# A change to a kernel

A Trainium2 kernel in raw Bass. Each change is traced through the code before it is run; then its result is given, and at the end why.

## The inputs

From the reference program:

~~~python
D_MODEL = 1024
BATCH = 1
SEQ = 2048
DEPTH = 1
CHUNK = 64
N_MIXERS = 2
N_POOL_LAYERS = (DEPTH + N_MIXERS - 1) // N_MIXERS
N_GLA_LAYERS = DEPTH // N_MIXERS
POOL_WIDTH = D_MODEL
POOL_WINDOWS = (2, 4, 8, 16)
POOL_GROUPS = len(POOL_WINDOWS)
POOL_GROUP_DIM = POOL_WIDTH // POOL_GROUPS
GLA_HEADS = 4
GLA_KEY_WIDTH = D_MODEL // 2
GLA_VALUE_WIDTH = D_MODEL
GLA_HEAD_K = GLA_KEY_WIDTH // GLA_HEADS
GLA_HEAD_V = GLA_VALUE_WIDTH // GLA_HEADS
GLA_GATE_RANK = 16
GLA_GATE_NORMALIZER = 16.0
GLA_IN_WIDTH = 2 * GLA_KEY_WIDTH + 2 * GLA_VALUE_WIDTH + GLA_GATE_RANK
RMS_EPS = 1e-6
GRID_W = 64
NA_W = D_MODEL // 2
NA_HEAD_DIM = 64
NA_HEADS = NA_W // NA_HEAD_DIM
NA_KH = 8
NA_KW = 16
ML_W = D_MODEL // 2
ML_HEADS = 4
ML_HEAD_DIM = ML_W // ML_HEADS
MIX_W = NA_W + ML_W
ML_CHUNK = 64
CONV_W = 5
EPS = 1e-6
IN_SPLITS = (NA_W,) * 4 + (ML_W,) * 5 + (ML_HEADS,) * 4
IN_W = 4 * NA_W + 5 * ML_W + 4 * ML_HEADS
_drawn_inputs = setup_inputs
def setup_inputs(seed=0):
    out = dict(first_inputs(seed))
    for name, value in second_inputs(seed + 1).items():
        if name != "x":
            out[name + "_2"] = value
    return out
def setup_inputs(seed=0):
    import zlib
    import numpy as np
    out = dict(_drawn_inputs(seed))
    spreads = {}
    factors = {'norm_w': 3.917,
     'pool_group_b': 5.295,
     'final_norm_w': 2.858,
     'b_ada_2': 4.042,
     'norm_w_2': 2.854,
     'conv_b_2': 64.0,
     'rpb_2': 8.0,
     'ml_norm_w_2': 3.64}
    for name, (base, spread) in spreads.items():
        noise = np.random.default_rng([zlib.crc32(name.encode()), seed]).standard_normal(out[name].shape)
        drawn = base * np.exp(spread * noise) if base else spread * noise
        out[name] = __import__('jax').numpy.asarray(drawn.astype(out[name].dtype))
    for name, factor in factors.items():
        out[name] = (out[name] * factor).astype(out[name].dtype)
    return out
~~~

## The kernel

This version passes the check below. Parts that the changes do not touch are left out, as marked.

~~~python
from contextlib import ExitStack
import concourse.bass as bass
from concourse import mybir
F32 = mybir.dt.float32
F32R = mybir.dt.float32r
ALU = mybir.AluOpType
ACT = mybir.ActivationFunctionType
P = 128
S = 2048
D = 1024
KT = D // P
NT = S // P
TB = 4
# ... lines 14 to 45 left out
    def sem(self, name, step=1, kind="engine"):
# ... lines 47 to 56 left out
    def dsem(self, name, kind="queue"):
        return self.sem(name, 16, kind)
    def dsems(self, name, n, kind="queue"):
# ... lines 60 to 70 left out
    def at(self, name, kb, shape, dt=F32):
        self.uid += 1
        return self.nc.alloc_sbuf_tensor_at(f"{name}_{self.uid}", list(shape), dt, offset=BASE + int(kb * 1024))
# ... lines 74 to 109 left out
class Norm:
    def __init__(self, k, hT, ident, mhalf, pairs):
        self.k, self.hT, self.ident, self.mhalf = k, hT, ident, mhalf
        self.tp = [pairs[m % 2 if m < 4 else 0] for m in range(NT)]
        early = [k.at(f"xe{i}", 96 + 4 * i, [P, D]) for i in range(4)]
        late = [k.at(f"xl{i}", (198, 202, 168)[i], [P, D]) for i in range(3)]
        self.x = [early[m % 4] if m < 12 else late[m % 3] for m in range(NT)]
        self.junk = [k.at("je", 112, [P, D]), k.at("jl", 172, [P, D])]
        self.st = k.at("nst", 206.78125, [P, NT, 3])
# ... lines 119 to 122 left out
    def load(self, e, w, m, place_read=None):
        if 4 <= m < 12:
            w.wait_ge(*self.turned.ge(2 * (m - 4) + 2))
        if m == 14:
            w.wait_ge(*place_read)
        if m == 15:
            w.wait_ge(*self.turned.ge(2 * 12 + 2))
        s, _ = self.x_in[m]
        e.dma_start(self.x[m][:], self.k.io["x"][0][m * P:(m + 1) * P, :]).then_inc(*s.inc())
    def square(self, e, w, m, place_read):
# ... lines 133 to 137 left out
        e.activation(self.junk[m >= 12][:], self.x[m][:], ACT.Square, accum_out=self.st[:, m, 0:1]).then_inc(*self.ssq.inc())
# ... lines 139 to 147 left out
    def stat(self, e, w, m):
        w.wait_ge(*self.ssq.ge(m + 1))
        e.tensor_scalar(self.st[:, m, 1:2], self.st[:, m, 0:1], 1.0 / D, EPS, ALU.mult, ALU.add).then_inc(*self.mean.inc())
# ... lines 151 to 160 left out
    def power(self, e, w, m):
        w.wait_ge(*self.mean.ge(m + 1))
        e.tensor_tensor(self.st[:, m, 2:3], self.st[:, m, 1:2], self.mhalf[:], ALU.pow).then_inc(*self.rstd.inc())
# ... lines 164 to 171 left out
class Mixer:
    def __init__(self, k, hT, banks, norm):
# ... lines 174 to 204 left out
        self.cols = [x for g in range(4) for x in (g * 256, g * 256 + P, D + g * 256, D + g * 256 + P)]
        self.order = [(4 * g + a, tb) for g in range(4) for tb in range(TB) for a in ((0, 1, 2, 3) if g else (2, 3, 0, 1))]
        self.rank = {u: u + 2 * KT if u < 2 else u + 2 * KT - 2 for u in range(16)}
        self.at = {x: n for n, x in enumerate(self.order)}
        self.bank = [n % 4 if n < 16 else (n - 16) % 5 for n in range(64)]
        self.pg = [banks[b] for b in self.bank]
        self.before = [max((p for p in range(n) if self.bank[p] == self.bank[n]), default=None) for n in range(64)]
# ... lines 212 to 231 left out
    def sp(self, e, out):
# ... lines 233 to 238 left out
        def gate_weights(g):
            w.wait_ge(*self.wp_full.ge(4 * g + 4))
            e.dma_start(self.rawg[:], self.win[:, :, D + g * 256:D + g * 256 + 256]).then_inc(*self.rawg_in.inc())
# ... lines 242 to 267 left out
        norm.load(e, w, 0)
        norm.load(e, w, 1)
        e.dma_start(self.nw[:], io["norm_w"][0].rearrange("(j p) -> p j", p=P), allow_slow_non_contiguous=True).then_inc(*self.nw_in.inc())
        e.dma_start(self.rawg[:, :, 0:P], self.win[:, :, D:D + P]).then_inc(*self.rawg_in.inc())
        e.dma_start(self.rawg[:, :, P:2 * P], self.win[:, :, D + P:D + 2 * P]).then_inc(*self.rawg2_in.inc())
        norm.load(e, w, 2)
        norm.load(e, w, 3)
        u_weights(0)
        group_w(0)
        for m in range(4, 8):
            norm.load(e, w, m)
# ... lines 279 to 281 left out
        for n, (u, tb) in enumerate(self.order):
            g, a = u // 4, u % 4
            if n < 8:
                norm.load(e, w, 8 + n, self.wp_full.ge(4))
# ... lines 286 to 300 left out
    def act(self, e, out):
# ... lines 302 to 314 left out
        def first_unit(a):
            w.wait_ge(*(self.rawg_in, self.rawg2_in)[a].ge(1))
            w.wait_ge(*self.nw_in.ge(1))
            for x in range(KT):
                e.activation(self.wu[2 + a][:, 0, x], self.rawg[:, x, a * P:(a + 1) * P], ACT.Copy,
                             scale=self.nw[:, x:x + 1]).then_inc(*self.w_hi.inc())
# ... lines 321 to 680 left out
class FirstOut:
    BANKS = (3, 4, 0, 1, 2, 5)
    def __init__(self, k, banks, mixer, ident, mhalf):
        self.k, self.mixer, self.ident, self.mhalf = k, mixer, ident, mhalf
        self.wv = k.io["pool_out_w"][0].rearrange("(k p) n -> p k n", p=P)
        self.pg, self.tp = [banks[i] for i in self.BANKS], banks[6:8]
        self.ws = [k.at(f"ws{i}", 32 * i, [P, 2, 4, D], F32R) for i in range(2)]
        self.ys = [k.at(f"ys{i}", 64 + 32 * i, [P, 2, KT, W], F32R) for i in range(2)]
        self.hr, self.xr = [k.at(f"hr{i}", 128 + 4 * i, [P, D]) for i in range(4)], k.at("xr", 144, [P, D])
        self.h1r = [k.at(f"h1{i}", 148 + 4 * i, [P, D]) for i in range(2)]
        self.A, self.B, self.fw, self.nw = k.at("A", 156, [P, D]), k.at("B", 168, [P, D]), k.at("fw", 172, [P, D]), k.at("onw", 184.25, [P, D])
        self.raw = [k.at(f"oraw{i}", 160 + 2 * i, [P, W]) for i in range(4)]
        self.tr = [k.at(f"tr{i}", 176 + 4 * i, [P, KT, P]) for i in range(2)]
        self.st = k.at("ost", 204, [P, NT, 6])
        self.raw_in, self.x_in, self.row_in = k.dsems("oraw_in", 4), k.dsem("ox_in"), k.dsem("row_in")
        self.hi, self.lo, self.full, self.added, self.scale = k.sem("o_hi"), k.sem("o_lo"), k.sem("o_full"), k.sem("added"), k.sem("scale")
# ... lines 697 to 704 left out
        self.before = {m: m - 5 for m in range(5, NT)}
    def split_to(self, n):
# ... lines 707 to 710 left out
        return self.ws[a // 4][:, 0, a % 4, sl], self.ws[a // 4][:, 1, a % 4, sl]
    def bank(self, m, c):
        return self.pg[(2 * m + c) % 6]
    def load(self, e, w, n):
        kind, a, b = self.jobs[n]
        if n >= 4:
            w.wait_ge(*self.lo.ge(n - 3))
        else:
            w.wait_ge(*self.mixer.w_lo.ge(30))
        if kind == "y":
            self.mixer.stored(w, b, a)
            src = self.k.yT[b * P:(b + 1) * P, a * W:(a + 1) * W]
        else:
            src = self.wv[:, a, b * W:(b + 1) * W]
        e.dma_start(self.raw[n % 4][:], src).then_inc(*self.raw_in[n % 4].inc())
# ... lines 726 to 739 left out
    def ahead_sp(self, e, w, n):
        for j in self.ahead[n]:
            self.load(e, w, j)
# ... lines 743 to 748 left out
    def sp(self, e, proj, gw):
        k, io, mixer = self.k, self.k.io, self.mixer
        w = Waits(e)
        def residual(m):
            if m:
                w.wait_ge(*self.added.ge(2 * m))
            e.dma_start(self.xr[:], io["x"][0][m * P:(m + 1) * P, :]).then_inc(*self.x_in.inc())
        w.wait_ge(*mixer.full.ge(64))
        residual(0)
        e.dma_start(self.A[:], k.mod[0, D:2 * D].partition_broadcast(P)).then_inc(*self.row_in.inc())
# ... lines 759 to 761 left out
        for n in self.later[0]:
            self.load(e, w, n)
        e.dma_start(self.B[:], k.mod[0, 0:D].partition_broadcast(P)).then_inc(*self.row_in.inc())
        e.dma_start(self.fw[:], io["final_norm_w"].partition_broadcast(P)).then_inc(*self.row_in.inc())
        for m in range(1, NT):
            for n in self.later[m]:
                self.load(e, w, n)
# ... lines 769 to 786 left out
    def turn_act(self, e, w, m):
        if m >= 2:
            w.wait_ge(*self.t_st[m % 2].ge(m // 2))
        elif m == 0:
            w.wait_ge(*self.scale.ge(1))
# ... lines 792 to 822 left out
    def add(self, e, w, m):
        for c in range(2):
# ... lines 825 to 829 left out
            e.tensor_tensor(self.hr[m % 4][:, sl], self.bank(m, c), self.xr[:, sl], ALU.add).then_inc(*self.added.inc())
    def average(self, e, w, m):
        w.wait_ge(*self.ssq.ge(m + 1))
        e.tensor_scalar(self.st[:, m, 1:2], self.st[:, m, 0:1], 1.0 / D, EPS, ALU.mult, ALU.add).then_inc(*self.mean.inc())
    def norm(self, e, w, m):
        w.wait_ge(*self.rstd.ge(m + 1))
        w.wait_ge(*self.row_in.ge(4))
        e.scalar_tensor_tensor(out=self.h1r[m % 2][:], in0=self.hr[m % 4][:], scalar=self.st[:, m, 2:3], in1=self.fw[:],
                               op0=ALU.mult, op1=ALU.mult).then_inc(*self.normed.inc())
    def average2(self, e, w, m):
        w.wait_ge(*self.ssq2.ge(m + 1))
        e.tensor_scalar(self.st[:, m, 4:5], self.st[:, m, 3:4], 1.0 / D, EPS, ALU.mult, ALU.add).then_inc(*self.mean2.inc())
    def modulate(self, e, w, m):
        w.wait_ge(*self.rstd2.ge(m + 1))
        w.wait_ge(*self.scale.ge(1))
        w.wait_ge(*self.normed.ge(m + 1))
        e.scalar_tensor_tensor(out=self.hr[m % 4][:], in0=self.h1r[m % 2][:], scalar=self.st[:, m, 5:6], in1=self.A[:],
                               op0=ALU.mult, op1=ALU.mult).then_inc(*self.scale.inc())
        w.wait_ge(*self.scale.last())
# ... lines 849 to 857 left out
    def dve(self, e, proj, gw):
        w = Waits(e)
        for m in range(NT):
            for n in self.later[m]:
                self.split_low(e, w, n)
            if m == 1:
                w.wait_ge(*self.row_in.ge(4))
                e.scalar_tensor_tensor(out=self.A[:], in0=self.A[:], scalar=1.0, in1=self.nw[:], op0=ALU.add, op1=ALU.mult).then_inc(*self.scale.inc())
# ... lines 866 to 883 left out
    def power(self, e, w, m):
        w.wait_ge(*self.mean.ge(m + 1))
        e.tensor_tensor(self.st[:, m, 2:3], self.st[:, m, 1:2], self.mhalf[:], ALU.pow).then_inc(*self.rstd.inc())
    def power2(self, e, w, m):
        w.wait_ge(*self.mean2.ge(m + 1))
        e.tensor_tensor(self.st[:, m, 5:6], self.st[:, m, 4:5], self.mhalf[:], ALU.pow).then_inc(*self.rstd2.inc())
# ... lines 890 to 926 left out
    def pe(self, e):
        mixer = self.mixer
        w = Waits(e)
        for m in range(NT):
# ... lines 931 to 941 left out
            for x in range(KT):
                w.wait_ge(*self.lo.ge(self.job[("y", m // 4, x)] + 1))
                w.wait_ge(*self.lo.ge(self.job[("w", x, 1)] + 1))
                for c in range(2):
                    sl = slice(c * W, (c + 1) * W)
                    t = mm3(e, self.bank(m, c), y[:, 0, x, o:o + P], y[:, 1, x, o:o + P],
                            self.ws[x // 4][:, 0, x % 4, sl], self.ws[x // 4][:, 1, x % 4, sl], x == 0, x == KT - 1)
# ... lines 949 to 952 left out
class GatedWeights:
    def __init__(self, k, out):
# ... lines 955 to 958 left out
        self.row = k.at("grow", 200, [P, D])
        self.row_in, self.raw_in, self.st = k.dsem("grow_in"), k.dsems("gw_in", 2), k.dsems("gw_st", 2, "pool")
# ... lines 961 to 966 left out
    def sp(self, e, w, m):
        k = self.k
        if m == 3:
# ... lines 970 to 972 left out
            e.dma_start(self.row[:], k.mod[0, 2 * D:3 * D].partition_broadcast(P)).then_inc(*self.row_in.inc())
# ... lines 974 to 1004 left out
PLAN = [("nz", 0), ("nz", 1), ("nz", 2), ("mk", 0), ("mk", 1), ("mk", 2), ("mk", 3), ("mq", 0), ("mq", 1), ("mq", 2),
# ... lines 1006 to 1008 left out
class Proj:
    FIRST = 5
    SLOT = (0, 1, 2, 3, 4, 0, 1, 2, 3, 0, 1, 2, 3, 4, 0, 1, 2, 3, 4, 0, 1, 2, 3, 4)
    BANKS = (0, 1, 2, 5, 3, 4, 6, 7)
    def __init__(self, k, banks, out, gw):
# ... lines 1014 to 1020 left out
        self.st = [k.at(f"st{i}", 184 + 2 * i, [P, W]) for i in range(2)]
# ... lines 1022 to 1035 left out
        work = [(PLAN[u][0], u, tb) for tb in range(TB) for u in range(self.FIRST)] + [("gates", 0, tb) for tb in range(TB)]
        for u in range(self.FIRST, len(PLAN)):
            name, j = PLAN[u]
            if name in ROW_BLOCKS:
                work += [(name, u, m) for m in range(NT) if j == 0]
            else:
                work += [(name, u, tb) for tb in range(TB)]
        self.work = work
        self.freed = {}
        for n, (name, u, tb) in enumerate(work):
# ... lines 1046 to 1049 left out
        self.prior = {u: max((x for x in range(u) if self.SLOT[x] == self.SLOT[u]), default=None) for u in range(len(PLAN))}
        jobs = [("h", 0, 0), ("h", 0, 1), ("h", 0, 2), ("h", 0, 3), ("w", 0)]
        self.early = {12: (0, 2), 13: (2, 4), 14: (4, 5)}
        self.ahead, self.after, nu = {}, {}, 5
        for n, (name, u, tb) in enumerate(work):
# ... lines 1055 to 1070 left out
            self.after[n] = (first, len(jobs))
# ... lines 1072 to 1076 left out
        for n, (name, u, tb) in enumerate(work):
# ... lines 1078 to 1083 left out
        for n, (name, u, tb) in enumerate(work):
# ... lines 1085 to 1088 left out
        self.mo0 = next(n for n, x in enumerate(work) if x[0] == "mo")
        self.row0 = [next(n for n, y in enumerate(work) if y[0] == x) for x in ROW_BLOCKS]
        self.mv0 = next(n for n, x in enumerate(work) if x[0] == "mv")
        self.g0 = g0 = self.mv0 - 1
        self.place = [n % 8 if n < g0 else (g0 + (n - g0) % 5) % 8 for n in range(len(work))]
# ... lines 1094 to 1100 left out
    def stored(self, i):
        return sum(1 for x in range(i % 2, i + 1, 2) if self.work[self.users[x]][0] != "nv")
    def v_stored(self, i):
        return sum((4, 6)[self.work[self.users[x]][2] % 2] for x in range(i % 2, i + 1, 2) if self.work[self.users[x]][0] == "nv")
    def stored_all(self, w, name):
        last = max(n for n, x in enumerate(self.work) if x[0] == name)
# ... lines 1107 to 1133 left out
    def load(self, e, w, n):
        j = self.jobs[n]
        if j[0] == "gates" or n in self.passing:
            return
        i = self.rawn[n]
        if i >= 2:
            w.wait_ge(*self.lo.ge(next(x for x, y in self.rawn.items() if y == i - 2) + 1))
        else:
            w.wait_ge(*self.out.lo.ge(48))
        r = self.raw[i % 2]
        if j[0] == "h":
            for m in range(4 * j[1], 4 * j[1] + 4):
                w.wait_ge(*self.out.t_st[m % 2].ge(m // 2 + 1))
            dst = r[:].rearrange("p k c -> p (k c)").rearrange("p (a t) -> p a t", a=2)
            src = self.hsrc[:, 2 * j[2]:2 * j[2] + 2, j[1] * W:(j[1] + 1) * W]
# ... lines 1149 to 1154 stand in the diff
            w.wait_ge(*self.lo.ge(self.job[("h", 1, x)] + 1))
        for m in range(4 * tb, 4 * tb + 4):
            w.wait_ge(*self.out.t_st[m % 2].ge(m // 2 + 1))
        src = self.hsrc[:, 2 * x:2 * x + 2, tb * W:(tb + 1) * W]
        e.dma_start(self.hraw[tb - 1][x][:], src).then_inc(*self.out.raw_in[x].inc())
    def split_high(self, e, w, n):
# ... lines 1161 to 1196 left out
    def early_sp(self, e, w, m):
        for n in range(*self.early.get(m, (0, 0))):
            self.load(e, w, n)
        if m == 15:
            self.load(e, w, self.job[("w", 1)])
# ... lines 1202 to 1214 left out
    def sp(self, e, fast, states):
        k, io, out, work = self.k, self.k.io, self.out, self.work
        w = Waits(e)
        for n, (name, u, m) in enumerate(work):
            for x in range(*self.ahead[n]):
                if x != self.job[("w", 1)]:
                    self.load(e, w, x)
# ... lines 1222 to 1228 left out
                for i in range(2):
                    w.wait_ge(*out.t_st[i].ge(8))
                e.dma_start(self.br[:], io["b_in_2"][0, 6 * W:7 * W].partition_broadcast(P)).then_inc(*self.row_in.inc())
                e.dma_start(self.wgr[:], self.win[:, :, 36 * P:36 * P + 16]).then_inc(*self.wg_in.inc())
            for x, b in ((1, 2), (2, 7)):
                if n + 4 == self.row0[x]:
# ... lines 1235 to 1242 stand in the diff
        left, right = (2 if tb == 0 else 0), (W + 2 if tb == 3 else W)
        o0 = tb * W - 2 + left
        w.wait_ge(*self.conv_step.ge(5 * i + 5))
        e.activation(ca[:, left:right], ca[:, left:right], ACT.Silu).then_inc(*self.conv_out.inc())
        w.wait_ge(*self.conv_out.last())
        e.dma_start(self.k.s[name][j * P:(j + 1) * P, o0:o0 + right - left], ca[:, left:right]).then_inc(*self.ca_st[i % 2].inc())
    def values_store(self, e, w, n):
        k, m, i = self.k, self.work[n][2], self.stage[n]
# ... lines 1251 to 1273 left out
    def act(self, e, fast, states):
# ... lines 1275 to 1277 left out
        for n, (name, u, tb) in enumerate(self.work):
# ... lines 1279 to 1322 left out
            for x in range(*self.after[n]):
# ... lines 1324 to 1328 left out
    def dve(self, e, fast, states):
# ... lines 1330 to 1332 left out
        for n, (name, u, tb) in enumerate(self.work):
# ... lines 1334 to 1377 left out
            for x in range(*self.after[n]):
# ... lines 1379 to 1381 left out
    def pool(self, e, fast, states):
# ... lines 1383 to 1385 left out
        for n, (name, u, tb) in enumerate(self.work):
# ... lines 1387 to 1407 left out
    def read_out(self, w, n):
        name = self.work[n][0]
# ... lines 1410 to 1413 left out
        elif name == "gates":
            w.wait_ge(*self.gsum.ge(self.work[n][2] + 1))
        else:
            w.wait_ge(*self.evac.ge(self.evac_at[n]))
    def pe(self, e, states):
# ... lines 1419 to 1421 left out
        for n, (name, u, tb) in enumerate(self.work):
# ... lines 1423 to 1453 left out
class Fast:
    N, ND, OUTS, SLOTS = 84, 6, 48, 10
# ... lines 1456 to 1464 left out
    def __init__(self, k, proj, states):
        self.k, self.proj, self.states = k, proj, states
        self.ws = k.dram("wsum", (3, 3, KT // 2 * P, 2, P))
# ... lines 1468 to 1482 left out
        nw = len(proj.work)
        self.nw = nw
        last = proj.place[nw - 5:]
        self.pp, self.pq, self.pr = [proj.banks[b] for b in last[0:2]], [proj.banks[b] for b in last[2:4]], proj.banks[last[4]]
# ... lines 1487 to 1501 left out
        for j in range(self.N):
# ... lines 1503 to 1505 left out
        self.at = {14 * (o // 8) + self.OUT_AT[o % 8][0]: o for o in range(self.OUTS)}
# ... lines 1507 to 1563 left out
    def sums(self, n):
        if n < 9:
            b, x = divmod(n, 3)
            return self.ws[b, x], self.columns(b, (0, 0, 1)[x], 0), self.columns(b, (1, 0, 1)[x], 1)
# ... lines 1568 to 1597 left out
    def weights_load(self, e, w, j):
# ... lines 1599 to 1604 left out
        src = self.ws[self.BLOCKS.index(name), self.ADDED.index(i), :, j0 // 2, :].rearrange("(k p) c -> p k c", p=P)
# ... lines 1606 to 1617 left out
    def weights_high(self, e, w, j):
# ... lines 1619 to 1627 left out
        e.activation(self.t[j % self.SLOTS][:, 0], self.weights_source(j), ACT.Copy, scale=-1.0 if i in (6, 7) else 1.0).then_inc(*self.t_hi.inc())
# ... lines 1629 to 1710 left out
    def sp(self, e, att):
# ... lines 1712 to 1718 left out
        for j in range(self.N):
            n, p = divmod(j, 14)
            if j + self.SLOTS < self.N:
# ... lines 1722 to 1733 left out
                    self.tokens_load(e, w, 1, i)
            att.early_sp(e, w, j)
    def act(self, e, att):
        w = Waits(e)
        self.weights_high(e, w, 4)
        for j in range(self.N):
# ... lines 1740 to 1746 stand in the diff
                w.wait_ge(*self.proj.row_step.ge(48))
                w.wait_ge(*self.o_z.ge(self.z_at[8 * (j // 14) - 1]))
                e.activation(self.part[q][:], self.pp[q], ACT.Copy).then_inc(*self.copied.inc())
            elif j in self.at:
                self.high(e, w, self.at[j])
            if j in self.late_x:
                self.tokens_high(e, w, *self.late_x[j])
    def high(self, e, w, o):
# ... lines 1755 to 1762 left out
        if name == "mz":
            e.activation(hi[:], lo[:] if o % 8 >= 4 else ps, ACT.Silu, bias=self.bias(o)).then_inc(*self.o_hi.inc())
            w.wait_ge(*self.o_hi.last())
            e.activation(hi[:], hi[:], ACT.Copy, scale=self.proj.mw[:, j:j + 1]).then_inc(*self.o_mul.inc())
# ... lines 1767 to 1802 left out
    def dve(self, e, att):
        w = Waits(e)
        self.weights_sum(e, w, 5)
        for j in range(self.N):
            n, p = divmod(j, 14)
            i, q = self.SEQ[p]
# ... lines 1809 to 1815 stand in the diff
                pass
            elif i == 2:
                w.wait_ge(*self.full.ge(j + 1))
                w.wait_ge(*self.copied.ge(2 * n + q + 1))
                e.tensor_tensor(part[:], self.pq[q], part[:], ALU.subtract).then_inc(*self.w_out.inc())
            elif i == 1:
                w.wait_ge(*self.full.ge(j + 1))
                w.wait_ge(*self.w_out.ge(4 * n + q + 1))
                e.tensor_tensor(part[:], self.pr, part[:], ALU.add).then_inc(*self.w_out.inc())
            elif self.at[j] % 8 < 4:
# ... lines 1826 to 1833 stand in the diff
                self.weights_sum(e, w, j + 6)
            if j - 1 in self.late_x:
                self.tokens_low(e, w, *self.late_x[j - 1])
            if j == 37:
                self.tokens_difference(e, w, 1)
        self.low(e, w, self.OUTS - 1)
# ... lines 1840 to 1850 left out
            e.dma_start(k.s[name + "h"][rows, ts], hi[:]).then_inc(*self.o_st[o % 3].inc())
            e.dma_start(k.s[name + "l"][rows, ts], lo[:]).then_inc(*self.o_st[o % 3].inc())
    def pool(self, e, att):
        w = Waits(e)
        for j in range(self.N):
            for o in (self.at.get(j - 1), self.at.get(j - 2)):
# ... lines 1857 to 1864 stand in the diff
        w = Waits(e)
# ... lines 1866 to 1872 stand in the diff
            elif i == 5:
                w.wait_ge(*self.o_z.ge(self.z_at[8 * n - 4 + q]))
            elif i == 2:
                w.wait_ge(*self.o_z.ge(self.z_at[8 * n - 2 + q]))
            elif i == 1:
                if q == 0 and n == 0:
# ... lines 1879 to 1893 left out
            ps = self.pr if i == 1 else (self.pp if i in (5, 3, 6) else self.pq)[q]
# ... lines 1895 to 1903 left out
    return "top" if i == 0 else "bot" if i == 7 else "mid"
class Attention:
    NP = 64
    def __init__(self, k, proj, fast, states, ident):
        self.k, self.proj, self.fast, self.states, self.ident = k, proj, fast, states, ident
        two = lambda name, a, b, shape, dt=F32: [k.at(f"{name}{i}", x, shape, dt) for i, x in enumerate((a, b))]
# ... lines 1910 to 1922 stand in the diff
        self.hd_in, self.z_in, self.vm_in, self.tab_in = k.dsems("hd_in", 2), k.dsems("z_in", 2), k.dsems("vm_in", 2), k.dsems("tab_in", 2)
        self.v_in, self.hd_0 = k.dsems("v_in", 4), k.dsem("hd_0")
        self.blocked, self.s_full, self.s_out = k.sem("blocked"), k.sem("as_full"), k.sem("s_out")
        self.raised, self.inverse, self.scaled = k.sem("raised"), k.sem("inverse"), k.sem("scaled")
        self.pt_full, self.pt_act, self.pt_dve = k.sem("pt_full"), k.sem("pt_act"), k.sem("pt_dve")
        self.o_full, self.o_out = k.sem("o_full"), k.sem("o_out")
# ... lines 1929 to 1931 left out
        self.due = {p: [] for p in range(self.NP + 3)}
# ... lines 1933 to 1942 left out
    def load(self, e, w, hp, j):
        k, b = self.k, hp % 2
        rows = slice(hp * P, (hp + 1) * P)
        if j[0] == "q":
            if hp >= 2:
                w.wait_ge(*self.s_full.ge(16 * (hp - 1)))
            cols = slice(j[2] * W, (j[2] + 1) * W)
            src = k.s[("nqh", "nql", "nkh", "nkl")[j[1]]][rows, cols]
            e.dma_start(self.hd[b][:, j[1], cols].bitcast(F32), src).then_inc(*(self.hd_in[b] if hp or j[2] else self.hd_0).inc())
        elif j[0] == "z":
            if hp >= 2:
                w.wait_ge(*self.o_out.ge(16 * (hp - 1)))
            cols = slice(j[1] * S // 2, (j[1] + 1) * S // 2)
            e.dma_start(self.zr[b][:, cols], k.s["nz"][rows, cols]).then_inc(*self.z_in[b].inc())
        elif j[0] == "v":
            if hp >= 2:
                w.wait_ge(*self.o_full.ge(16 * (hp - 1)))
            g = slice(4 * j[1], 4 * j[1] + 4)
            e.dma_start(self.vm[b][:, g], k.VM[hp, :, g]).then_inc(*self.vm_in[b].inc())
        else:
            if hp >= 2:
                w.wait_ge(*self.s_out.ge(32 * (hp - 1)))
                w.wait_ge(*self.blocked.ge(self.MASKS * (hp - 1)))
            r, y0 = slice(32 * j[1], 32 * j[1] + 32), 4 - j[1]
            for a in range(2):
                e.dma_start(self.tab[b][r, :, a, :],
                            k.Z[a, 2 * hp:2 * hp + 2, :, y0 * 40:(y0 + 12) * 40].rearrange("h c y -> c h y")).then_inc(*self.tab_in[b].inc())
    def values(self, e, w, p):
# ... lines 1971 to 1975 left out
        e.dma_start(self.vr[p % 4][0:32 * nb, :], src).then_inc(*self.v_in[p % 4].inc())
    def early_sp(self, e, w, m):
        proj, fast = self.proj, self.fast
        if m in (72, 74):
            fast.stored(w, 32)
            w.wait_ge(*fast.full.ge(m))
            for j in self.jobs:
                if j[0] == "q" and j[2] < 2 and j[1] // 2 == (m - 72) // 2:
                    self.load(e, w, 0, j)
        if m == 74:
            fast.weighed(w)
            for j in self.jobs:
                if j[0] == "t":
                    self.load(e, w, 0, j)
            fast.stored(w, 40)
            for j in self.jobs:
                if j[0] == "q" and j[2] >= 2:
                    self.load(e, w, 0, j)
        if m == 78:
# ... lines 1995 to 1997 left out
            for x in range(2):
                for j in self.jobs:
                    if j[0] == "vz"[x]:
                        self.load(e, w, 0, j)
# ... lines 2002 to 2004 left out
    def sp(self, e, w, tail):
        proj, states = self.proj, self.states
        w.wait_ge(*self.fast.full.ge(self.fast.N))
# ... lines 2008 to 2014 left out
        for p in range(self.NP + 3):
            if p + 2 < self.NP:
                self.values(e, w, p + 2)
            for hp, j in self.due[p]:
                self.load(e, w, hp, j)
            tail.early_sp(e, w, p)
    def first_pe(self, e, w):
        self.scores(e, w, 0)
        self.scores(e, w, 1)
    def first_dve(self, e, w):
        self.lower(e, w, 0)
        self.lower(e, w, 1)
# ... lines 2027 to 2034 stand in the diff
            w.wait_ge(*self.s_out.ge(n + 1))
            if n >= 8:
                w.wait_ge(*self.pt_full.ge(n - 7))
            e.activation(self.pr[n % 8][:, 0:N], self.sr[n % 4][:, 0:N], ACT.Exp, bias=self.st[:, n, 0:1], scale=-1.0,
                         accum_out=self.st[:, n, 1:2]).then_inc(*self.raised.inc())
    def act(self, e, w, tail):
        for p in range(self.NP + 3):
            if 2 <= p < self.NP:
                self.raise_e(e, w, p)
            q = p - 2
            if 0 <= q < self.NP:
                n, N = 2 * q + 1, (self.blocks(q) + 1) * P
# ... lines 2047 to 2051 left out
                e.activation(self.ptr[n % 4][:, 0:N], self.pT[1][:, 0:N], ACT.Copy).then_inc(*self.pt_act.inc())
            tail.early_act(e, w, p)
            q = p - 3
            if 0 <= q < self.NP and q % 2:
# ... lines 2056 to 2058 left out
    def lower(self, e, w, p):
# ... lines 2060 to 2062 left out
        N = nk * 40
# ... lines 2064 to 2068 left out
        for hh in range(2):
# ... lines 2070 to 2073 left out
            e.tensor_tensor_reduce(out=self.sr[n % 4][:, 0:N], in0=self.pS[n % 4][:, 0:N], in1=tab[:, hh, a, 40 * u0:40 * u0 + N],
                                   scale=-0.125, scalar=3.0e38, op0=ALU.add, op1=ALU.min,
                                   accum_out=self.st[:, n, 0:1]).then_inc(*self.s_out.inc())
    def invert(self, e, w, q):
        w.wait_ge(*self.raised.ge(2 * q + 2))
        e.reciprocal(self.st[:, 2 * q:2 * q + 2, 2], self.st[:, 2 * q:2 * q + 2, 1]).then_inc(*self.inverse.inc())
# ... lines 2080 to 2086 stand in the diff
            tail.between_dve(e, w, p)
            q = p - 2
            if 0 <= q < self.NP:
                n, N = 2 * q, (self.blocks(q) + 1) * P
                if q == 0:
                    self.fast.stored(w, self.fast.OUTS - 1)
# ... lines 2093 to 2095 left out
                e.tensor_copy(self.ptr[n % 4][:, 0:N], self.pT[0][:, 0:N]).then_inc(*self.pt_dve.inc())
            q = p - 3
            if 0 <= q < self.NP:
# ... lines 2099 to 2129 left out
    def scale(self, e, w, q):
        N = self.window(q)[1] * 40
        w.wait_ge(*self.inverse.ge(q + 1))
        w.wait_ge(*self.blocked.last())
        nb = self.blocks(q)
        for n in (2 * q, 2 * q + 1):
            rows = self.pr[n % 8][:, 0:N].rearrange("p (b c) -> p b c", b=nb)
            e.tensor_scalar(rows[:, :, 0:P], rows[:, :, 0:P], self.st[:, n, 2:3], 1.0, ALU.mult, ALU.mult).then_inc(*self.scaled.inc())
            e.tensor_scalar(self.er[n % 8][:, 0:32 * nb].rearrange("p (b c) -> p b c", b=nb), rows[:, :, P:160], self.st[:, n, 2:3], 1.0,
                            ALU.mult, ALU.mult).then_inc(*self.scaled.inc())
    def pool(self, e, w, tail):
# ... lines 2141 to 2147 stand in the diff
        hp, i, a = self.pairs[p]
        ks, nk = self.window(p)
        k0, N = (0, 24)[a], nk * 40
        b = self.hd[hp % 2]
        if hp == 0:
            w.wait_ge(*self.hd_0.ge(4))
# ... lines 2154 to 2161 left out
        for x, (q, kk) in enumerate(((0, 2), (0, 3), (1, 2))):
            for hh in range(2):
                r = slice(64 * hh, 64 * hh + 64)
                keys = b[r, kk, :].rearrange("p (r c) -> p r c", c=64)[:, ks:ks + nk, k0:k0 + 40]
                t = e.matmul(self.pS[(2 * p + hh) % 4][:, 0:N], b[r, q, (2 * i + a) * P:(2 * i + a + 1) * P], keys,
                             start=x == 0, stop=x == 2)
        t.then_inc(*self.s_full.inc())
    def pe(self, e, w, tail):
        for p in range(self.NP + 3):
            if 1 <= p and p + 1 < self.NP:
                self.scores(e, w, p + 1)
            q = p - 2
            if 0 <= q < self.NP:
# ... lines 2175 to 2177 left out
                for x in range(2):
                    n = 2 * q + x
                    probs = self.pr[n % 8]
# ... lines 2181 to 2187 left out
            if 0 <= q < self.NP:
# ... lines 2189 to 2196 left out
                for j in range(nb + 1):
                    for hh in range(2):
                        d = slice(64 * hh, 64 * hh + 64)
                        r = slice(0, P) if j < nb else slice(0, 32 * nb)
                        v = self.vm[hp % 2][:, g0 + j, a, d] if j < nb else self.vr[q % 4][r, d]
# ... lines 2202 to 2204 left out
class Gates:
# ... lines 2206 to 2222 left out
    def act(self, e, w, step):
        X, L = self.X, self.L
        if step == 1:
# ... lines 2226 to 2228 left out
            e.activation(X["em"][:], X["w"][:], ACT.Exp, scale=-1.0).then_inc(*self.pre.inc())
# ... lines 2230 to 2285 left out
            e.tensor_tensor(X["I"][:], X["nN"][:], X["b"][:], ALU.subtract).then_inc(*v.inc())
# ... lines 2287 to 2327 left out
class States:
# ... lines 2329 to 2343 left out
    def at(self, s):
        return (NT - 1 - s, 1, s) if s < NT else (s - NT, 0, s - 1)
# ... lines 2346 to 2389 left out
    def act(self, e, w, n):
        self.g.act(e, w, n - self.g0)
        s = n - self.s0
        if 0 <= s < NT:
# ... lines 2394 to 2397 left out
            e.activation(self.kT[:].rearrange("p h d -> p (h d)"), self.pT, ACT.Copy, scale=P ** -0.5).then_inc(*self.kt_out.inc())
# ... lines 2399 to 2460 left out
            else:
                w.wait_ge(*self.g.v.ge(Gates.DONE))
            for h in range(4):
                t = e.transpose(self.pT[:, h * P:(h + 1) * P], self.kC[:, h, :], self.ident[:])
            t.then_inc(*self.turned.inc())
class Tail:
# ... lines 2467 to 2476 stand in the diff
        self.CC = at2("CC", 176, 96, [P, 2, 4, P + 1])
        self.eb = [at2("eb0", 32, 34, [P, 4, P]), at2("eb1", 8, 10, [P, 4, P])]
# ... lines 2479 to 2485 stand in the diff
        b = att.last
        self.pX, self.pB, self.pA = b[2], b[4], b[7]
        assert att.numbers[1] == att.numbers[0] + 1
        self.pN = k.spread(att.numbers[0], 2)
        self.po = [b[3], b[5], b[6]]
        d2 = lambda name: k.dsems(name, 2)
# ... lines 2492 to 2503 left out
    def early_sp(self, e, w, p):
        k, att = self.k, self.att
        for x in self.due.get(p, ()):
# ... lines 2507 to 2510 left out
            for y in range(2):
                e.dma_start(self.ws[x][:, y].bitcast(F32), k.wg[y, x]).then_inc(*self.w_in.inc())
# ... lines 2513 to 2552 left out
    def early_pool(self, e, w, p):
        if p == 22:
            for d in range(2):
                s = 1 if d == 0 else -1
                e.memset(self.mask[:, d, :], 0.0).then_inc(*self.const.inc())
                w.wait_ge(*self.const.last())
                e.affine_select(out=self.mask[:, d, :], in_=self.mask[:, d, :], compare_op=ALU.is_ge, fill=NEG, base=0,
                                pattern=[[s, P]], channel_multiplier=-s).then_inc(*self.const.inc())
            e.memset(self.mhalf[:], -0.5).then_inc(*self.const.inc())
# ... lines 2562 to 2566 left out
        if p == 64:
# ... lines 2568 to 2570 left out
            self.invert(e, w, 0)
# ... lines 2572 to 2628 left out
    def x_load(self, e, w, m):
# ... lines 2630 to 2633 left out
        e.dma_start(self.xr[m % 2][:], self.k.h[m * P:(m + 1) * P, :]).then_inc(*self.x_in[m % 2].inc())
# ... lines 2635 to 2643 left out
    def mask_in(self, e, w, c, d):
# ... lines 2645 to 2647 left out
        e.tensor_tensor(self.eb[c % 2][d][:], self.nb[c % 2][:, d], self.mask[:, d:d + 1, :].to_broadcast([P, 4, P]),
# ... lines 2649 to 2744 left out
    def invert(self, e, w, c):
        w.wait_ge(*self.mom.ge(9 * c + 9))
        e.tensor_tensor(self.rs[:, c, :], self.rs[:, c, :], self.mhalf[:], ALU.pow).then_inc(*self.power.inc())
        w.wait_ge(*self.power.last())
        e.tensor_tensor(self.mb[:, c, :], self.mv[:, c, :, 0], self.rs[:, c, :], ALU.mult).then_inc(*self.power.inc())
        w.wait_ge(*self.power.last())
        e.tensor_scalar(self.mb[:, c, :], self.mb[:, c, :], -1.0, 1.0, ALU.mult, ALU.mult).then_inc(*self.power.inc())
    def normalise(self, e, w, c):
        b = self.hb[c % 2]
        w.wait_ge(*self.power.ge(3 * c + 3))
        for h in range(4):
            e.activation(b[:, h, :], b[:, h, :], ACT.Identity, bias=self.mb[:, c, h:h + 1], scale=self.rs[:, c, h:h + 1]).then_inc(*self.normal.inc())
# ... lines 2757 to 2790 left out
    def product_n(self, e, w, m, c):
# ... lines 2792 to 2799 left out
        for x in range(4):
            mm3(e, self.po[n % 3], hi[:, x], lo[:, x], self.ws[x][:, 0, sl], self.ws[x][:, 1, sl], x == 0, False)
    def product_m(self, e, w, m, c):
        n, sl = 2 * m + c, slice(c * W, (c + 1) * W)
        w.wait_ge(*self.m_lo.ge(m + 1))
        for x in range(4):
            t = mm3(e, self.po[n % 3], self.ym[:, 0, x], self.ym[:, 1, x], self.ws[4 + x][:, 0, sl], self.ws[4 + x][:, 1, sl], False, x == 3)
        t.then_inc(*self.full.inc())
    def add(self, e, w, m, c):
# ... lines 2809 to 2813 left out
        e.tensor_tensor(self.hr[m % 4][:, sl], self.po[n % 3], self.xr[m % 2][:, sl], ALU.add).then_inc(*self.added.inc())
    def square(self, e, w, m):
        w.wait_ge(*self.added.ge(2 * m + 2))
        w.wait_ge(*self.ssq.last())
        e.activation(self.junk[:], self.hr[m % 4][:], ACT.Square, accum_out=self.st[:, m, 0:1]).then_inc(*self.ssq.inc())
    def average(self, e, w, m):
        w.wait_ge(*self.ssq.ge(m + 1))
        e.tensor_scalar(self.st[:, m, 1:2], self.st[:, m, 0:1], 1.0 / D, EPS, ALU.mult, ALU.add).then_inc(*self.mean.inc())
    def root(self, e, w, m):
        w.wait_ge(*self.mean.ge(m + 1))
        e.tensor_tensor(self.st[:, m, 2:3], self.st[:, m, 1:2], self.mhalf[:, 0:1], ALU.pow).then_inc(*self.rstd.inc())
    def norm(self, e, w, m):
# ... lines 2826 to 2828 left out
        e.scalar_tensor_tensor(out=hr[:], in0=hr[:], scalar=self.st[:, m, 2:3], in1=self.fw[:], op0=ALU.mult, op1=ALU.mult).then_inc(*self.normed.inc())
    def sp(self, e, w):
        att = self.att
# ... lines 2832 to 2843 left out
        e.dma_start(self.fw[:], self.k.io["final_norm_w_2"].partition_broadcast(P)).then_inc(*self.row_in.inc())
# ... lines 2845 to 2906 left out
    def pool(self, e, w):
        w.wait_ge(*self.att.o_full.ge(64))
        e.memset(self.v1[1][:, :, P:P + 1], 1.0).then_inc(*self.const.inc())
        for r in range(NT + 1):
# ... lines 2911 to 2915 left out
            if 1 <= r < NT:
                self.gate(e, w, r)
                self.invert(e, w, r)
        self.root(e, w, NT - 1)
    def pe(self, e, w):
        att = self.att
# ... lines 2922 to 2939 left out
def whole(k):
    k.gates_out = [k.at(n, 204.75 + 0.5 * i, [P, 8, NT]) for i, n in enumerate(("wT", "uT", "eT", "mpB", "dcB"))]
    with ExitStack() as ctx:
# ... lines 2943 to 2945 left out
        ident, mhalf = k.at("ident", 207.3125, [P, P]), k.at("mhalf", 206.75, [P, 1])
        const = k.sem("const")
        first = len(k.used)
        norm = Norm(k, hT, ident, mhalf, ((banks[4], banks[7]), (banks[5], banks[6])))
        mixer = Mixer(k, hT, banks, norm)
        over = [x for x in k.used[first:] if x not in (mixer.full, mixer.y_step)]
        out = FirstOut(k, banks, mixer, ident, mhalf)
# ... lines 2953 to 2956 left out
        with k.nc.Block() as block:
# ... lines 2958 to 2966 left out
            def pool(e):
                w = Waits(e)
                make_identity(e, ident, const)
                e.memset(mhalf[:], -0.5).then_inc(*const.inc())
# ... lines 2971 to 3023 left out
def program(nc, io, out):
    k = Kernel(nc, io, out)
    k.yT = k.dram("yT", (D, S))
    k.mod = k.dram("mod", (1, 3 * D))
    k.h = k.dram("h", (S, D))
    k.hT2 = k.dram("hT2", (D, S))
# ... lines 3030 to 3036 left out
    k.wg = k.dram("wg", (2, KT, P, D))
# ... lines 3038 to 3047 left out
def kernel(**inputs):
# ... lines 3049 to 3053 left out
    for name in _INS:
        a = np.ascontiguousarray(inputs[name])
        arrays[f"in_{name}"] = a
        io[name] = nc.dram_tensor(f"in_{name}", a.shape, mybir.dt.from_np(a.dtype), kind="ExternalInput").ap()
    out = nc.dram_tensor("out", (1, S, D), F32, kind="ExternalOutput").ap()
# ... lines 3059 to 3061 left out
~~~

## The check

Each version is built for the chip and then run in the instruction-level simulator with its race detector on. The run must end, and the outputs must be finite and agree with the reference within bounds. A version can fail by a data race, a semaphore race, a deadlock, NaN or inf, wrong values, a read of memory that it has not written, or a refusal by the build. The simulator fills memory that was never written with NaN and refuses most reads of bytes that still belong to an earlier tile.

## Change 1, to the kernel above

~~~diff
--- before.py
+++ after.py
@@ -1149,6 +1149,9 @@
         else:
             dst, src = r[:], self.win[:, :, self.cols[j[1]]:self.cols[j[1]] + P]
         e.dma_start(dst, src).then_inc(*self.raw_in[i % 2].inc())
+    def loads_at(self, n):
+        at = self.row0[0] + 12
+        return [y for y in ([n] if n < at else range(at, at + 3) if n == at else [n + 2]) if y < len(self.work)]
     def pass_load(self, e, w, tb, x):
         w.wait_ge(*self.out.full.ge(NT))
         if tb == 2:
@@ -1235,8 +1238,9 @@
                     w.wait_ge(*self.row_step.ge(NT * x))
                     e.dma_start(self.br[:], io["b_in_2"][0, b * W:(b + 1) * W].partition_broadcast(P)).then_inc(*self.row_in.inc())
             states.sp(e, w, n + 1)
-            for x in range(*self.after[n]):
-                self.load(e, w, x)
+            for y in self.loads_at(n):
+                for x in range(*self.after[y]):
+                    self.load(e, w, x)
     def conv_end(self, e, w, n):
         name, u, tb = self.work[n]
         i, j, ca = self.convs[n], PLAN[u][1], self.ca[self.convs[n] % 2]
@@ -1740,7 +1744,7 @@
             i, q = self.SEQ[j % 14]
             if j + 5 < self.N:
                 self.weights_high(e, w, j + 5)
-            if j == self.N - 2:
+            if j == self.N - 4:
                 att.first_act(e, w)
             if i == 5:
                 w.wait_ge(*self.full.ge(j + 1))
@@ -1809,7 +1813,7 @@
             before = self.at.get(j - 1)
             if before is not None and before % 8 >= 4:
                 self.low(e, w, before)
-            if j == self.N - 2:
+            if j == self.N - 4:
                 att.first_dve(e, w)
             part = self.part[q]
             if i == 5:
@@ -1826,8 +1830,8 @@
                 self.low(e, w, self.at[j])
             else:
                 self.summed(e, w, self.at[j])
-            if j == self.N - 2:
-                att.invert(e, w, 0)
+            if self.N - 3 <= j < self.N - 1:
+                att.invert(e, w, j - self.N + 3)
             if j + 4 < self.N:
                 self.weights_low(e, w, j + 4)
             if j + 6 < self.N:
@@ -1857,8 +1861,8 @@
                 if o is not None and (o % 8 < 4) == (o == self.at.get(j - 1)):
                     self.store(e, w, o)
             att.early_pool(e, w, j)
-            if j == self.N - 2:
-                att.first_pool(e, w)
+            if self.N - 3 <= j < self.N - 1:
+                att.scale(e, w, j - self.N + 3)
         self.store(e, w, self.OUTS - 2)
         self.store(e, w, self.OUTS - 1)
     def pe(self, e, att):
@@ -1866,7 +1870,7 @@
         for j in range(self.N):
             n, p = divmod(j, 14)
             i, q = self.SEQ[p]
-            if j == self.N - 2:
+            if j == self.N - 4:
                 att.first_pe(e, w)
             if n == 0 and i in (5, 2):
                 self.proj.read_out(w, self.nw - 5 + (0 if i == 5 else 2) + q)
@@ -1910,13 +1914,13 @@
         self.hd, self.zr = two("hd", 64, 0, [P, 4, S], F32R), two("z", 32, 168, [P, S])
         self.tab, self.mid = two("tab", 120, 184.125, [P, 2, 2, 480]), two("mid", 135.5, 96, [P, 2, 2, 480])
         self.vm = two("vm", 40, 143, [P, 8, 2, P])
-        self.vr = [k.at(f"v{i}", 199.25 + 0.5 * i, [96, P]) for i in range(4)]
+        self.vr = [k.at(f"v{i}", 199.625 + 0.5 * i, [96, P]) for i in range(4)]
         self.sr = [k.at(f"s{i}", 48 + 1.875 * i, [P, 480]) for i in range(4)]
         self.yr = [k.at(f"y{i}", 55.5 + i, [P, 256]) for i in range(2)]
-        self.pr = [k.at(f"p{i}", (191.625 if i < 4 else 96) + 1.875 * i, [P, 480]) for i in range(8)]
+        self.pr = [k.at(f"p{i}", (127.75 if i < 4 else 96) + 1.875 * i, [P, 480]) for i in range(8)]
         self.er = [k.at(f"e{i}", 57.5 + 0.375 * i, [P, 96]) for i in range(8)]
         self.ptr = [k.at(f"pt{i}", 111 + 2 * i, [P, W]) for i in range(4)]
-        self.st = k.at("ast", 201.25, [P, 128, 3])
+        self.st = k.at("ast", 201.625, [P, 128, 3])
         places = proj.reserved + fast.places
         self.numbers, self.last = [proj.BANKS[i] for i in places], [proj.banks[i] for i in places]
         self.pS, self.pT, self.pO = self.last[0:4], self.last[4:6], self.last[6]
@@ -2027,8 +2031,6 @@
     def first_act(self, e, w):
         self.raise_e(e, w, 0)
         self.raise_e(e, w, 1)
-    def first_pool(self, e, w):
-        self.scale(e, w, 0)
     def raise_e(self, e, w, p):
         N = self.window(p)[1] * 40
         for n in (2 * p, 2 * p + 1):
@@ -2080,7 +2082,7 @@
     def dve(self, e, w, tail):
         for p in range(self.NP + 3):
             q = p - 1
-            if 1 <= q < self.NP:
+            if 2 <= q < self.NP:
                 self.invert(e, w, q)
             if 2 <= p < self.NP:
                 self.lower(e, w, p)
@@ -2141,7 +2143,7 @@
         for p in range(self.NP + 3):
             if 9 <= p % 16 < 13 and p // 16 < 3:
                 self.block(e, w, p // 16 + 1, p % 16 - 9)
-            if 1 <= p - 1 < self.NP:
+            if 2 <= p - 1 < self.NP:
                 self.scale(e, w, p - 1)
             tail.early_pool(e, w, p)
     def scores(self, e, w, p):
@@ -2467,10 +2469,10 @@
     def __init__(self, k, att, ident):
         self.k, self.att, self.ident = k, att, ident
         at2 = lambda name, a, b, shape, dt=F32: [k.at(f"{name}{i}", x, shape, dt) for i, x in enumerate((a, b))]
-        self.ws = [k.at(f"tws{x}", (151, 159, 64, 72, 80, 88, 128, 40)[x], [P, 2, D], F32R) for x in range(KT)]
-        self.fw = k.at("tfw", 188.25, [P, D])
+        self.ws = [k.at(f"tws{x}", (151, 159, 64, 72, 80, 88, 191.625, 40)[x], [P, 2, D], F32R) for x in range(KT)]
+        self.fw = k.at("tfw", 128, [P, D])
         self.raw = at2("traw", 121, 116, [P, W])
-        self.mask, self.mhalf = k.at("mask", 203.0625, [P, 2, P]), k.at("tmhalf", 203, [P, 4])
+        self.mask, self.mhalf = k.at("mask", 203.1875, [P, 2, P]), k.at("tmhalf", 203.125, [P, 4])
         self.kC = at2("kC", 136, 0, [P, 4, 2 * P])
         self.q, self.o, self.z = at2("q", 38, 22, [P, 4, P]), at2("o", 140, 26, [P, 4, P]), at2("mz", 125, 28, [P, 4, P])
         self.nb, self.v1 = at2("nb", 180.0625, 4, [P, 2, 4, P]), at2("v1", 61.5, 100.03125, [P, 4, P + 1])
@@ -2479,7 +2481,7 @@
         self.ib = [at2("ib0", 12, 36, [P, 4, P]), at2("ib1", 14, 16, [P, 4, P])]
         self.hb, self.yb, self.ym = at2("hb", 18, 20, [P, 4, P]), k.at("yb", 24, [P, 4, P]), k.at("ym", 48, [P, 2, 4, P], F32R)
         self.yn = [[k.at(f"yn{i}{x}", ((119, 123), (172, 174))[i][x], [P, 4, P], F32R) for x in range(2)] for i in range(2)]
-        self.xr, self.junk = at2("txr", 192.25, 196.25, [P, D]), k.at("junk", 168, [P, D])
+        self.xr, self.junk = at2("txr", 132, 57.5, [P, D]), k.at("junk", 168, [P, D])
         self.hr = [k.at(f"thr{i}", (104, 108, 112, 184.25)[i], [P, D]) for i in range(4)]
         self.rd, self.bn, self.mv = k.at("rd", 52, [P, NT, 2, 4]), k.at("bn", 52.5, [P, NT, 4, 6]), k.at("mv", 54, [P, NT, 4, 2])
         self.rs, self.mb, self.st = k.at("rs", 54.5, [P, NT, 4]), k.at("mb", 54.75, [P, NT, 4]), k.at("tst", 55, [P, NT, 3])
~~~

### Trace

1. The diff in order.
 - Proj: new `loads_at(n)`. SP's `after` loads run two work items ahead from `row0[0] + 12`. This touches `raw[2]`, `raw_in` and `lo`.
 - Fast act, dve, pe: `first_act`, `first_dve` and `first_pe` move from j = 82 to j = 80.
 - Fast dve: `invert(0)` at 82 becomes `invert(0)`, `invert(1)` at 81 and 82.
 - Fast pool: `first_pool` (scale 0) at 82 becomes `scale(0)`, `scale(1)` at 81 and 82.
 - Attention: `vr` 199.25 to 199.625, `pr` 0..3 191.625 to 127.75, `st` 201.25 to 201.625. The dve and pool loops start at pair 2. `first_pool` is deleted.
 - Tail: `ws[6]` 128 to 191.625, `fw` 188.25 to 128, `mask` and `mhalf` up, `xr` to 132 and 57.5.

2. `loads_at`, with a = `row0[0]+12`. For n = a-1 the list is [a-1]. For n = a it is a, a+1, a+2. For n = a+1 it is [a+3]. For the last n = L-1 it is [L+1], dropped, and L-3 gives [L-1]. Every index is visited once and in ascending order, so no job is lost or doubled.

3. Can the early loads overwrite a raw slot? `load` waits `self.lo.ge(...)` of the job numbered i-2 in the same slot before the DMA. Its increment goes to `raw_in[i % 2]`, so one slot still has one load in flight. The Trainium skill's DMA page says that only the full 16 means landed, and that with two DMAs in flight on one semaphore a wait for the first one's count can pass before the first has fully landed. The `lo` wait keeps a semaphore to one load.

4. Can SP now hang? At n = a the third group may wait for `lo` of the first, which DVE produces in `for x in range(*self.after[n])` of items a and a+1. SP has already issued `states.sp(e, w, n + 1)` before these loads, so item a+1's state loads are out. A load of `after[n+2]` needs at most the `lo` of `after[n+1]`, and that group's raw data was issued one trip earlier. An `ahead` range past a would reorder numbers; the lines that fill `ahead` are left out, and nothing printed shows such a range there.

5. Pair bookkeeping. `first_*` handle scores, lower and raise for pairs 0 and 1, and the loops still begin at `2 <= p` and `scores(p + 1)` from p = 1. For `N - 3 <= j < N - 1`, j = 81 gives 0 and j = 82 gives 1. The loops start with q = 2 in dve and p-1 = 2 in pool. Invert and scale therefore cover 0..63 once each. `inverse` counts 1, 2, 3 and so on in step with `inverse.ge(q + 1)`.

6. Cross-engine order at 80..82. PE at 80 issues scores 0 and 1 before product 80. DVE at 80 lowers 0 and 1, bringing `s_out` to 4. ACT at 80 raises, bringing `raised` to 4. DVE at 81 waits `raised` 2 and at 82 waits 4. Pool at 81 waits `inverse` 1 and at 82 waits 2. ACT's raises need only DVE step 80, and DVE's lowers need PE's start of step 80. No printed wait points forward.

7. Are the operands there by 80? `hd_0` gets four increments from the `j[2] == 0` loads, issued by SP at m = 72 and 74 after `fast.full.ge(m)`, both earlier than product 80. Pair 0's top window reads the first key rows. The tables load at m = 74. The masking that raises `blocked` sits in left-out `early_pool` lines; `scale` waits `blocked.last()`. V and z at m = 78 are not needed by scores, lower or raise.

8. Are the four score banks free at 80? `pS = self.last[0:4]`, from `proj.reserved + fast.places`. Fast holds five banks: `pp` two, `pq` two, `pr` one. That leaves three reserved, so the fourth score bank is a Fast bank. The waits `z_at[8 * n - 4 + q]` for `pp` and `z_at[8 * n - 2 + q]` for `pq` show outputs 4, 5 on `pp` and 6, 7 on `pq` last in a round. Steps 80..83 are p = 10..13, so they fit those four outputs. `pr` serves only i == 1, evacuated by `w_out` earlier, and is the one Fast bank idle by then. The order of `fast.places` is left out; a first place of `pr` fits both the old and the new start, while any other would make 80 unsafe. Scores' own bank waits are in left-out lines too.

9. Attention's space. `tab` 0 ends at 120 + 7.5 = 127.5. `pr` 0..3 span 127.75..135.25, and `mid` 0 starts at 135.5. `pr` 4..7 span 103.5..111. `vr` spans 199.625..201.625, `st` 201.625..203.125, `mhalf` 203.125..203.141, and `mask` 203.1875..204.1875, below `gates_out` at 204.75. No two overlap.

10. Who held 127.75..135.25 in Fast before ACT's first write at 80? Those allocations are left out. The neighbour `tab` 0 is filled at m = 74 behind `fast.weighed(w)`. No printed buffer of Fast lies in the gap.

11. Tail's space. `ws[6]` 191.625..199.625 begins where `tab` 1 ends (184.125 + 7.5) and stops at `vr`; with `pr` gone no attention buffer lies under it, so its early load by `due` meets less than before. `fw` 128..132 and `xr` 0 132..136 lie over `pr` 0..3 and the start of `mid` 0; `kC` 0 begins at 136. `xr` 1 57.5..61.5 lies over `er` (57.5..60.5) and stops where `v1` 0 starts.

12. Do the loads of `fw` and `xr` wait for those readers? `fw` and `xr` previously lay over `tab` 1, `pr` 0..3 and `vr` 0, 1, whose last readers are pairs 60 and 61. The new `xr` 1 also meets `er` 6 and 7, read by PE for pair 63. `tail.sp` follows the whole attention SP loop, and its waits (lines 2832 to 2843) and `x_load`'s are left out. Tail's pool opens with `att.o_full.ge(64)`, the natural gate; no printed line contradicts one on SP.

13. Weighing. The riskiest new accesses are ACT's write of `pr` 0 at j = 80 and the `xr` 1 load over `er`; both rest partly on unprinted waits. The printed counters, loop bounds and addresses all agree, down to `vr` meeting `ws[6]` at 199.625. The score-bank write at 80 is closed by `pr` being Fast's only bank idle in steps 80..83. The forecast is a pass, with a race as the likeliest alternative.

Verdict before the run: it passes the check (chance of passing: 70 in 100).

### Result

The version passed the check. It also gave the right result on a Trainium2 chip.

## Why change 1 passed

A near version failed with a data race:

~~~text
RaceCondition: Single-core race (core 0)
WRITE(txr1_468_14066) without proper synchronization with prior op READ(y0_375_6495) that updates xl_in1_29 to 368, but this WRITE only waited on xl_in1_29 >= 352. Both are SDMA packets (numbered per (queue, engine) ring, over the whole run, in the order their producers registered them): prior is packets on HWDGE queue of Activation (qActDynamicHW) engines 0,1,2,3,4,5,6,7,8,9,10,11,12,13,14,15 (#169 on engine 0); current is packets on HWDGE queue of SP (qSPDynamicHW) engines 0,1,2,3,4,5,6,7,8,9,10,11,12,13,14,15 (#602 on engine 0): different DMA queues, and nothing but a waited semaphore order [cut]
[cut]
~~~

From that version to this one:

~~~diff
--- before.py
+++ after.py
@@ -2482,5 +2482,5 @@
         self.hb, self.yb, self.ym = at2("hb", 18, 20, [P, 4, P]), k.at("yb", 24, [P, 4, P]), k.at("ym", 48, [P, 2, 4, P], F32R)
         self.yn = [[k.at(f"yn{i}{x}", ((119, 123), (172, 174))[i][x], [P, 4, P], F32R) for x in range(2)] for i in range(2)]
-        self.xr, self.junk = at2("txr", 132, 56, [P, D]), k.at("junk", 168, [P, D])
+        self.xr, self.junk = at2("txr", 132, 57.5, [P, D]), k.at("junk", 168, [P, D])
         self.hr = [k.at(f"thr{i}", (104, 108, 112, 184.25)[i], [P, D]) for i in range(4)]
         self.rd, self.bn, self.mv = k.at("rd", 52, [P, NT, 2, 4]), k.at("bn", 52.5, [P, NT, 4, 6]), k.at("mv", 54, [P, NT, 4, 2])
~~~

One place where this change can break is the new address of the residual buffers, `at2("txr", 132, 57.5, [P, D])`. Each is 4 KiB, so `txr1` holds 57.5 to 61.5.

Below it lies `self.yr = [k.at(f"y{i}", 55.5 + i, [P, 256]) ...]`, 1 KiB each: `y0` 55.5 to 56.5 and `y1` 56.5 to 57.5. The upper edge, 61.5, is where `at2("v1", 61.5, ...)` begins. The buffer fits exactly between them.

The near version placed it at 56, so it covered 56 to 60: the top half of `y0` and all of `y1`. Its message names that pair: a DMA on SP's queue writes `txr1` without waiting for a DMA on Activation's queue that reads `y0`. The write had waited for `xl_in1_29` >= 352, and the read brings it to 368, one increment of 16 later. The message says only a waited semaphore orders different DMA queues, and the Trainium skill's DMA page agrees that shared engines give no completion order.

Between the two versions only the address differs, so disjoint bytes remove this hazard, not a wait.

Inside its span `txr1` still lies over `er`, 57.5 to 60.5. The SP waits for those readers are left out; the passing run shows the checker found that reuse ordered.

The trace in hindsight. The forecast was right, but the deciding edge was not tested. Step 11 came nearest: it gives `txr1` as 57.5..61.5 and checks `v1` above and `er` beneath, but not `yr`, which ends at 57.5.

Step 12 offers "`att.o_full.ge(64)`, the natural gate" as a guess; the near run shows SP's actual waits did not cover the `y0` store. Its "last readers are pairs 60 and 61" holds for `pr` 0..3 and `vr` 0, 1, but is unsupported for `tab` 1: the second buffer also serves the last head pair, and the pair order is left out.

Step 8's bank choice, step 4's load order and step 10's earlier tenants rested on left-out lines; the pass settles them for the checker. Step 13 still calls the score-bank write at 80 "closed", which step 8 had left to the unprinted order of `fast.places`. The sums of step 9 recount correctly.

To carry over. When a change moves a buffer to a hand-set address, add up both edges against every neighbour, including one whose last reader is a store DMA on another queue, since waits on compute semaphores need not cover that store.
